# A change to a kernel

A Trainium2 kernel in raw Bass. Each change is traced through the code before it is run; then its result is given, and at the end why.

## The inputs

From the reference program:

~~~python
D_MODEL = 1024
BATCH = 1
SEQ = 1024
DEPTH = 1
DEC_BATCH = 8
DEC_SEQ = 8
PAST_LEN = 8192
PAGE_SIZE = 128
N_Q_HEADS = 8
N_KV_HEADS = 2
HEAD_DIM = 64
GQA_GROUP = N_Q_HEADS // N_KV_HEADS
ATT_WIDTH = N_Q_HEADS * HEAD_DIM
KV_WIDTH = N_KV_HEADS * HEAD_DIM
WINDOW = 128
ROPE_THETA = 500000.0
ROT_DIM = HEAD_DIM // 4
POOL_WINDOWS = (2, 4, 8, 16)
POOL_GROUPS = 4
POOL_WIDTH = D_MODEL - ATT_WIDTH
POOL_GROUP_DIM = POOL_WIDTH // POOL_GROUPS
POOL_STATE = 15
MIX_WIDTH = ATT_WIDTH + POOL_WIDTH
IN_WIDTH = ATT_WIDTH + 2 * KV_WIDTH + POOL_WIDTH
N_EXPERTS = 64
TOP_K = 8
N_EXPERT_GROUPS = 8
TOPK_GROUPS = 4
D_EXPERT = 256
D_SHARED = 256
ROUTED_SCALE = 2.5
EXPERT_BLOCK = 128
PLE_DIM = 256
EPS = 1e-6
kernel_name = 'hymba_swa_sink_pool_moe_ple_step'
_drawn_inputs = setup_inputs
def setup_inputs(seed: int = 0) -> dict:
    key = jax.random.key(seed)
    ks = jax.random.split(key, 32)
    def nrm(k, shape, scale):
        return jax.random.normal(k, shape, jnp.float32) * scale
    win = min(WINDOW, PAST_LEN)
    L = DEPTH
    return {
        'x_prompt': nrm(ks[0], (BATCH, SEQ, D_MODEL), 1.0),
        'x_sample': nrm(ks[1], (DEC_BATCH, DEC_SEQ, D_MODEL), 1.0),
        'cache_k': nrm(ks[2], (L, DEC_BATCH, win, N_KV_HEADS, HEAD_DIM), 1.0),
        'cache_v': nrm(ks[3], (L, DEC_BATCH, win, N_KV_HEADS, HEAD_DIM), 1.0),
        'state_pool': nrm(ks[4], (L, DEC_BATCH, POOL_STATE, POOL_WIDTH), 1.0),
        'p_prompt': nrm(ks[5], (L, BATCH, SEQ, PLE_DIM), 1.0),
        'p_sample': nrm(ks[6], (L, DEC_BATCH, DEC_SEQ, PLE_DIM), 1.0),
        'g_mix': 1.0 + nrm(ks[7], (L, D_MODEL), 0.02),
        'w_in': nrm(ks[8], (L, D_MODEL, IN_WIDTH), D_MODEL ** -0.5),
        'attn_sinks': nrm(ks[9], (L, N_Q_HEADS), 1.0),
        'w_pool': nrm(ks[10], (L, POOL_GROUPS, POOL_GROUP_DIM, POOL_GROUP_DIM), POOL_GROUP_DIM ** -0.5),
        'pool_scale': 1.0 + nrm(ks[11], (L, POOL_WIDTH), 0.1),
        'g_att_out': 1.0 + nrm(ks[12], (L, ATT_WIDTH), 0.02),
        'g_pool_out': 1.0 + nrm(ks[13], (L, POOL_WIDTH), 0.02),
        'w_out': nrm(ks[14], (L, MIX_WIDTH, D_MODEL), MIX_WIDTH ** -0.5),
        'g_ffn': 1.0 + nrm(ks[15], (L, D_MODEL), 0.02),
        'w_router': nrm(ks[16], (L, D_MODEL, N_EXPERTS), D_MODEL ** -0.5),
        'router_bias': nrm(ks[17], (L, N_EXPERTS), 0.01),
        'w_exp_gate': nrm(ks[18], (L, N_EXPERTS, D_MODEL, D_EXPERT), D_MODEL ** -0.5),
        'w_exp_up': nrm(ks[19], (L, N_EXPERTS, D_MODEL, D_EXPERT), D_MODEL ** -0.5),
        'w_exp_down': nrm(ks[20], (L, N_EXPERTS, D_EXPERT, D_MODEL), D_EXPERT ** -0.5),
        'w_sh_gate': nrm(ks[21], (L, D_MODEL, D_SHARED), D_MODEL ** -0.5),
        'w_sh_up': nrm(ks[22], (L, D_MODEL, D_SHARED), D_MODEL ** -0.5),
        'w_sh_down': nrm(ks[23], (L, D_SHARED, D_MODEL), D_SHARED ** -0.5),
        'g_ple': 1.0 + nrm(ks[24], (L, D_MODEL), 0.02),
        'w_ple_gate': nrm(ks[25], (L, D_MODEL, D_MODEL), D_MODEL ** -0.5),
        'w_ple_proj': nrm(ks[26], (L, PLE_DIM, D_MODEL), PLE_DIM ** -0.5),
        'g_final': 1.0 + nrm(ks[27], (D_MODEL,), 0.02),
    }
def setup_inputs(seed=0):
    import zlib
    import numpy as np
    out = dict(_drawn_inputs(seed))
    spreads = {}
    factors = {'g_ple': 154.406, 'g_final': 30.096}
    for name, (base, spread) in spreads.items():
        noise = np.random.default_rng([zlib.crc32(name.encode()), seed]).standard_normal(out[name].shape)
        drawn = base * np.exp(spread * noise) if base else spread * noise
        out[name] = jnp.asarray(drawn.astype(out[name].dtype))
    for name, factor in factors.items():
        out[name] = (out[name] * factor).astype(out[name].dtype)
    return out
~~~

## The kernel

This version passes the check below. Parts that the changes do not touch are left out, as marked.

~~~python
from contextlib import ExitStack
import numpy as np
import concourse.bass as bass
from concourse import mybir
F32 = mybir.dt.float32
F32R = mybir.dt.float32r
BF16 = mybir.dt.bfloat16
I32 = mybir.dt.int32
U32 = mybir.dt.uint32
ALU = mybir.AluOpType
ACT = mybir.ActivationFunctionType
AX = mybir.AxisListType
P = 128
D = 1024
SEQ = 1024
PROMPT_TILES = SEQ // P
SEQS = 8
STEPS = 8
NS = SEQS * STEPS
TILES = PROMPT_TILES + 1
SAMPLE = PROMPT_TILES
PAST = 8192
HEADS, KV_HEADS, HD = 8, 2, 64
GROUP = HEADS // KV_HEADS
ATT = HEADS * HD
KV = KV_HEADS * HD
POOL = D - ATT
IN_W = ATT + 2 * KV + POOL
K0, V0, U0 = ATT, ATT + KV, ATT + 2 * KV
WINDOW = 128
HALF = HD // 8
THETA = 500000.0
POOL_WINDOWS = (2, 4, 8, 16)
PG = len(POOL_WINDOWS)
PREFIX = 15
KC = D // P
E = 64
EG = 8
TOP = 8
TOP_GROUPS = 4
FE = 256
FC = FE // P
ROUTED_SCALE = 2.5
PLE = 256
EPS = 1e-6
SCALE = HD ** -0.5
NEG = -1e30
CAP = 212
ROUNDS = -(-(SEQ + NS) // CAP)
BLK = (P, CAP - P)
OVER_ROW = E * CAP
SPARE_ROW = OVER_ROW + (SEQ + NS) * TOP
Y_ROWS = SPARE_ROW + CAP
def after(eng, sem, value):
    if not (isinstance(value, int) and value <= 0):
        eng.wait_ge(sem, value)
def pool_after(pool, passed, sem, value):
    after(pool, sem, value)
    pool.sem_inc(passed, 1)
class Chain:
    def __init__(self, eng, sem):
        self.eng, self.sem, self.n = eng, sem, 0
    def did(self, ins):
        ins.then_inc(self.sem, 1)
        self.n += 1
    def wait(self):
        self.eng.wait_ge(self.sem, self.n)
    def clear(self):
        self.wait()
        self.eng.sem_clear(self.sem)
        self.n = 0
def rstd(own, pool, dst, src, width, half, ready):
    own.did(pool.tensor_scalar(dst, src, 1.0 / width, EPS, ALU.mult, ALU.add))
    own.wait()
    pool.tensor_tensor(dst, dst, half, ALU.pow).then_inc(ready, 1)
def build(nc, a, o, c):
    rows_dram = nc.dram_tensor("rows_dram", (TILES * P, D), F32, kind="Internal").ap()
    y_dram = nc.dram_tensor("y_dram", (Y_ROWS, D), F32, kind="Internal").ap()
    o_dram = nc.dram_tensor("o_dram", (4, P, HD), F32, kind="Internal").ap()
    with ExitStack() as ctx:
        def sb(name, shape, dt=F32):
            return ctx.enter_context(nc.sbuf_tensor(name, shape, dt))
        keep = dict(
            resid=sb("resid", [P, TILES, D]),
            ident=sb("ident", [P, P]),
            raw_g=sb("raw_g", [P, KC, FE]), raw_u=sb("raw_u", [P, KC, FE]), raw_d=sb("raw_d", [P, FC, D]),
            place=sb("place", [P, E + 2, TILES]),
            w8=sb("w8", [P, TILES, TOP]),
            slots=sb("slots", [P, TILES * TOP], I32),
            rounds=sb("rounds", [1, 1], I32),
            y_row=sb("y_row", [1, ROUNDS * E], I32),
            **{n: ctx.enter_context(nc.semaphore(n)) for n in ("g_ld", "u_ld", "d_ld", "passed")},
        )
        mixer(nc, a, o, c, keep, o_dram)
        router(nc, a, c, keep, rows_dram, y_dram)
        experts(nc, a, c, keep, rows_dram, y_dram)
        output(nc, a, o, keep, y_dram)
def mixer(nc, a, o, c, keep, o_dram):
    resid, ident = keep["resid"], keep["ident"]
    with ExitStack() as ctx:
        def sb(name, shape, dt=F32):
            return ctx.enter_context(nc.sbuf_tensor(name, shape, dt))
        def sem(name):
            return ctx.enter_context(nc.semaphore(name))
        w_in = sb("w_in", [P, KC, IN_W])
        w_out = sb("w_out", [P, KC, D])
        w_pool = sb("w_pool", [P, PG, P])
        g_mix = sb("g_mix", [P, D])
        g_mid = sb("g_mid", [P, D])
        p_scale = sb("p_scale", [P, POOL])
        sink = sb("sink", [P, HEADS])
        sink_s = sb("sink_s", [P, KV_HEADS])
        pick = sb("pick", [P, KV_HEADS, HEADS])
        picked = sb("picked", [P, KV_HEADS, HEADS])
        rope = sb("rope", [P, TILES, 2, HALF])
        amask = sb("amask", [P, 2, 2 * P])
        smask = sb("smask", [P, 2, P + NS])
        pmat = sb("pmat", [P, 3, PG, P])
        row = sb("row", [P, D])
        colT = sb("colT", [P, KC, P])
        z = sb("z", [P, IN_W])
        rt = sb("rt", [P, 4, HEADS + KV_HEADS, HALF])
        qT = sb("qT", [P, GROUP, P])
        kT = sb("kT", [P, 2 * P])
        v_prev = sb("v_prev", [P, KV])
        u_prev = sb("u_prev", [P, POOL])
        prob = sb("prob", [P, HEADS, 2 * P])
        probT = sb("probT", [P, HEADS, 2, P])
        dT = sb("dT", [P, PG, P])
        mix = sb("mix", [P, D])
        junk = sb("junk", [P, D], BF16)
        o_s = sb("o_s", [P, 4, HD])
        st = sb("st", [P, 8])
        half = sb("half", [P, 2])
        mx = sb("mx", [P, HEADS])
        m8 = sb("m8", [P, 3, HEADS])
        den = sb("den", [P, HEADS])
        rden = sb("rden", [P, HEADS])
        late = keep["raw_d"][:].rearrange("p f d -> p (f d)")
        vc = late[:, 0:SEQS * KV].rearrange("p (b k) -> p b k", b=SEQS)
        ustate = late[0:SEQS * PREFIX, 1024:1024 + POOL]
# ... lines 142 to 148 left out
        X = [ctx.enter_context(nc.psum_tensor(f"X{i}", [P, 512], F32)) for i in range(2)]
        Z = [ctx.enter_context(nc.psum_tensor(f"Z{i}", [P, 512], F32)) for i in range(2)]
        S = [ctx.enter_context(nc.psum_tensor(f"S{i}", [P, 512], F32)) for i in range(4)]
# ... lines 152 to 163 left out
        NCONST = 13
# ... lines 165 to 223 left out
        def _(pool):
            pool.memset(resid[NS:P, SAMPLE, :], 0.0).then_inc(zeroed, 1)
            pool.wait_ge(zeroed, 1)
            pool.memset(ident[:], 0.0).then_inc(ident_set, 1)
            pool.wait_ge(ident_set, 1)
            pool.affine_select(out=ident[:], in_=ident[:], compare_op=ALU.not_equal, fill=1.0, base=0,
                               pattern=[[-1, P]], channel_multiplier=1).then_inc(ident_set, 1)
            pool.memset(kT[:, 0:P], 0.0).then_inc(zeroed, 1)
            pool.memset(v_prev[:], 0.0).then_inc(zeroed, 1)
            pool.memset(u_prev[:], 0.0).then_inc(zeroed, 1)
            pool.memset(half[:], -0.5).then_inc(zeroed, 1)
            pool.wait_ge(zeroed, 5)
            own = Chain(pool, pool_own)
            def norms(t, n):
                pool_after(pool, keep["passed"], sumsq, t + 1)
                rstd(own, pool, st[0:n, 1:2], st[0:n, 0:1], D, half[0:n, 0:1], rstd_ready)
                pool_after(pool, keep["passed"], mix_sq, 2 * t + 2)
                rstd(own, pool, st[0:n, 4:6], st[0:n, 2:4], ATT, half[0:n, :], rstd_ready)
                own.clear()
            def keep_previous(t):
                pool_after(pool, keep["passed"], o_done, t + 1)
                pool.tensor_copy(kT[:, 0:P], kT[:, P:2 * P]).then_inc(prev_copied, 1)
                pool.tensor_copy(v_prev[:], z[:, V0:U0]).then_inc(prev_copied, 1)
                pool.tensor_copy(u_prev[:], z[:, U0:IN_W]).then_inc(prev_copied, 1)
            norms(0, P)
            keep_previous(0)
            with pool.Fori(1, PROMPT_TILES) as t:
                norms(t, P)
                keep_previous(t)
            norms(SAMPLE, NS)
        @block.tensor
        def _(pe):
            def transposes(t, n, ready, bank_free, done):
                pe.wait_ge(ready, t + 1)
                after(pe, bank_free, 2 * t)
                for b in range(2):
                    for k in range(4):
                        ins = pe.transpose(X[b][:, k * n:(k + 1) * n], row[0:n, (4 * b + k) * P:(4 * b + k + 1) * P],
                                           ident[0:n, 0:n])
                    ins.then_inc(done, 1)
# ... lines 264 to 384 left out
            def square_sum(t, n, src):
                act.activation(junk[0:n, :], src, ACT.Square, accum_out=st[0:n, 0:1]).then_inc(sumsq, 1)
            def col_copy(t, n, tr, ev):
                act.wait_ge(tr, 2 * t + 1)
                act.activation(colT[:, 0:4, 0:n], X[0][:, 0:4 * n].rearrange("p (k q) -> p k q", k=4),
                               ACT.Copy).then_inc(ev, 1)
# ... lines 391 to 400 left out
            def k_copy(t, n):
                act.wait_ge(qk_tr, t + 1)
                act.activation(kT[:, P:P + n], X[1][:, 0:n], ACT.Copy).then_inc(qk_ev, 1)
# ... lines 404 to 506 left out
            def pool_scale(t, n):
                dve.wait_ge(y_done, t + 1)
                dve.tensor_tensor(mix[0:n, ATT:D], X[0][0:n, :], p_scale[0:n, :], ALU.mult).then_inc(mix_raw, 1)
# ... lines 510 to 599 left out
def router(nc, a, c, keep, rows_dram, y_dram):
    resid, ident, place, w8, slots, rounds, y_row = (
        keep[n] for n in ("resid", "ident", "place", "w8", "slots", "rounds", "y_row"))
    LAST = TILES - 1
    with ExitStack() as ctx:
        def sb(name, shape, dt=F32):
            return ctx.enter_context(nc.sbuf_tensor(name, shape, dt))
        def sem(name):
            return ctx.enter_context(nc.semaphore(name))
# ... lines 609 to 641 left out
        prod = sb("prod", [P, TOP, E])
        maskf = sb("maskf", [P, E])
        maskb = sb("maskb", [P, E], BF16)
        sofar = sb("sofar", [P, E], BF16)
        pe_pos = sb("pe_pos", [P, E])
        sel8 = sb("sel8", [P, TOP])
        sums = sb("sums", [P, 2])
        tmp = sb("tmp", [P, 2, TILES * TOP])
        top = sb("top", [1, 2])
        cnt = sb("cnt", [1, 6, E])
        one_f = sb("one_f", [1, P])
        shift = sb("shift", [P, E])
        X = [ctx.enter_context(nc.psum_tensor(f"RX{i}", [P, 512], F32)) for i in range(2)]
        R, G, U, C = (ctx.enter_context(nc.psum_tensor(n, [P, 512], F32)) for n in ("RR", "RG", "RU", "RC"))
        Y = [ctx.enter_context(nc.psum_tensor(f"RY{i}", [P, 512], F32)) for i in range(2)]
        w_ld, sumsq, row_ready, row_st, x_tr, x_ev, r_done, g_done, u_done, e_ready, s_ready, h_ready, y_done = (
            sem(n) for n in ("w_ld2", "sumsq2", "row_ready", "row_st", "x_tr2", "x_ev2", "r_done", "g_done", "u_done",
                             "e_ready", "s_ready", "h_ready2", "y_done2"))
        y_added, mask_ready, placed, consts, count_done = (
            sem(n) for n in ("y_added", "mask_ready", "placed", "consts2", "count_done"))
        shift_ready, rounds_known, cleared = sem("shift_ready"), sem("rounds_known"), sem("cleared")
        dve_own, pool_own, rstd_ready = sem("dve_own_router"), sem("pool_own_router"), sem("rstd_ready2")
        block = ctx.enter_context(nc.Block())
        @block.sync
        def _(sp):
            for dst, src in ((g_ffn[:], a["g_ffn"][0:1, :].broadcast_to([P, D])),
                             (w_r[:], a["w_router"][0].rearrange("(p k) e -> p k e", k=KC)),
                             (s_gate[:], a["w_sh_gate"][0].rearrange("(p k) f -> p k f", k=KC)),
                             (s_up[:], a["w_sh_up"][0].rearrange("(p k) f -> p k f", k=KC)),
                             (s_down[:], a["w_sh_down"][0].rearrange("(f p) d -> p f d", p=P)),
                             (bias[:], a["router_bias"][0:1, :].broadcast_to([P, E])),
                             (tri_f[:], c["tri"]), (iota_e[:], c["iota_e"]), (valid[:], c["valid"])):
                sp.dma_start(dst, src).then_inc(w_ld, 16)
            sp.dma_start(keep["raw_d"][:], a["w_exp_down"][0, 0].rearrange("(f p) d -> p f d", p=P)).then_inc(
                keep["d_ld"], 16)
            with sp.Fori(0, TILES) as t:
                at = sp.snap(t * P)
                sp.wait_ge(row_ready, t + 1)
                sp.dma_start(rows_dram[bass.ds(at, P)], row[:]).then_inc(row_st, 16)
            sp.wait_ge(row_st, 16 * TILES)
            sp.wait_ge(rounds_known, 1)
            n_rounds = sp.value_load(rounds[0:1, 0:1], min_val=1, max_val=ROUNDS)
            with sp.If(n_rounds > 1):
                whole = (Y_ROWS - OVER_ROW) // P
                with sp.Fori(0, whole) as i:
                    at = sp.snap(i * P + OVER_ROW)
                    sp.dma_start(y_dram[bass.ds(at, P)], zero[:]).then_inc(cleared, 16)
                rest = Y_ROWS - OVER_ROW - whole * P
                sp.dma_start(y_dram[Y_ROWS - rest:Y_ROWS], zero[0:rest, :]).then_inc(cleared, 16)
                sp.wait_ge(cleared, 16 * whole + 16)
        @block.gpsimd
        def _(pool):
            pool.memset(ones[:], 1.0).then_inc(consts, 1)
            pool.memset(sofar[:], 0.0).then_inc(consts, 1)
            pool.memset(place[:, E:E + 2, :], 0.0).then_inc(consts, 1)
            pool.memset(half[:], -0.5).then_inc(consts, 1)
            pool.memset(zero[:], 0.0).then_inc(consts, 1)
            pool.wait_ge(consts, 5)
            own = Chain(pool, pool_own)
            with pool.Fori(0, TILES) as t:
                pool_after(pool, keep["passed"], sumsq, t + 1)
                rstd(own, pool, st[:, 2:3], st[:, 0:1], D, half[:], rstd_ready)
                own.clear()
        @block.tensor
        def _(pe):
            def tile(t):
                pe.wait_ge(row_ready, t + 1)
                after(pe, x_ev, 2 * t)
                for b in range(2):
                    for k in range(4):
                        ins = pe.transpose(X[b][:, k * P:(k + 1) * P], row[:, (4 * b + k) * P:(4 * b + k + 1) * P],
                                           ident[:])
                    ins.then_inc(x_tr, 1)
                pe.wait_ge(x_ev, 2 * t + 2)
                after(pe, s_ready, t)
                for k in range(KC):
                    ins = pe.matmul(R[:, 0:E], colT[:, k, :], w_r[:, k, :], start=(k == 0), stop=(k == KC - 1))
                ins.then_inc(r_done, 1)
                after(pe, h_ready, t)
                for bank, w, done in ((G, s_gate, g_done), (U, s_up, u_done)):
                    for f in range(FC):
                        for k in range(KC):
                            ins = pe.matmul(bank[:, f * P:(f + 1) * P], w[:, k, f * P:(f + 1) * P], colT[:, k, :],
                                            start=(k == 0), stop=(k == KC - 1))
                    ins.then_inc(done, 1)
                pe.wait_ge(mask_ready, t + 1)
                after(pe, placed, t)
                pe.matmul(C[:, 0:E], tri[:], maskb[:], start=True, stop=False)
                pe.matmul(C[:, 0:E], ones[:], sofar[:], start=False, stop=True).then_inc(count_done, 1)
                pe.wait_ge(h_ready, t + 1)
                after(pe, y_added, 2 * t)
                for half in range(2):
                    for f in range(FC):
                        ins = pe.matmul(Y[half][:], hid[:, f, :], s_down[:, f, half * 512:(half + 1) * 512],
                                        start=(f == 0), stop=(f == FC - 1))
                    ins.then_inc(y_done, 1)
            pe.wait_ge(w_ld, 16 * 9)
            pe.wait_ge(consts, 5)
            tile(0)
            with pe.Fori(1, TILES) as t:
                tile(t)
            pe.wait_ge(placed, TILES)
            pe.matmul(C[0:1, 0:E], ones[:, 0:1], sofar[:], start=True, stop=True).then_inc(count_done, 1)
            pe.wait_ge(shift_ready, 1)
            pe.matmul(C[:, 0:E], one_f[:], cnt[:, 5, :], start=True, stop=True).then_inc(count_done, 1)
        @block.scalar
        def _(act):
            def square_sum(t):
                act.activation(junk[:], resid[:, t, :], ACT.Square, accum_out=st[:, 0:1]).then_inc(sumsq, 1)
            def tile(t, then):
                act.wait_ge(x_tr, 2 * t + 1)
                act.activation(colT[:, 0:4, :], X[0][:].rearrange("p (k q) -> p k q", k=4),
                               ACT.Copy).then_inc(x_ev, 1)
                act.wait_ge(row_ready, t + 1)
                then()
                act.wait_ge(r_done, t + 1)
                act.activation(score[:], R[:, 0:E], ACT.Exp, scale=-1.0).then_inc(e_ready, 1)
                act.wait_ge(g_done, t + 1)
                act.activation(sg[:, 0, :], G[:, 0:FC * P], ACT.Exp, scale=-1.0).then_inc(e_ready, 1)
            square_sum(0)
            tile(0, lambda: square_sum(1))
            with act.Fori(1, LAST) as t:
                tile(t, lambda: square_sum(t + 1))
            tile(LAST, lambda: None)
        @block.vector
        def _(dve):
# ... lines 768 to 836 left out
            def places(t):
# ... lines 838 to 840 left out
                own.wait()
                own.did(dve.tensor_copy(place[:, 0:E, t], pe_pos[:]))
                own.did(dve.tensor_tensor(sofar[:], sofar[:], maskf[:], ALU.add))
                hot_sum(pe_pos[:], pos8[:, t, :])
                own.wait()
                dve.tensor_copy(sums[:, 0:1], sums[:, 1:2]).then_inc(placed, 1)
            def shared(t):
# ... lines 848 to 855 left out
                dve.tensor_tensor(hid[:].rearrange("p f q -> p (f q)"), sg[:, 1, :], U[:, 0:FC * P],
                                  ALU.mult).then_inc(h_ready, 1)
            def tile(t, then):
                dve.wait_ge(x_tr, 2 * t + 2)
# ... lines 860 to 870 left out
            dve.wait_ge(w_ld, 16 * 9)
            dve.wait_ge(consts, 5)
            own.did(dve.tensor_copy(tri[:], tri_f[:]))
            own.wait()
# ... lines 875 to 925 left out
            own.clear()
            dve.wait_ge(rounds_known, 1)
            n_rounds = dve.value_load(rounds[0:1, 0:1], min_val=1, max_val=ROUNDS)
            with dve.If(n_rounds > 1):
                for t in range(TILES):
                    own.did(dve.tensor_tensor(
                        hot[:], iota_e[:].rearrange("p (a e) -> p a e", a=1).broadcast_to([P, TOP, E]),
                        idx8[:, t, :].rearrange("p (k e) -> p k e", e=1).broadcast_to([P, TOP, E]), ALU.is_equal))
                    own.wait()
                    hot_sum(shift[:], sel8[:])
                    own.did(dve.tensor_scalar(v8[:], pos8[:, t, :], CAP + 0.5, None, ALU.is_gt))
                    own.wait()
                    own.did(dve.tensor_tensor(sel8[:], sel8[:], v8[:], ALU.mult))
                    own.wait()
                    own.did(dve.tensor_tensor(row_of[:, t * TOP:(t + 1) * TOP], row_of[:, t * TOP:(t + 1) * TOP],
                                              sel8[:], ALU.add))
                own.clear()
            own.did(dve.tensor_tensor(
                tmp[:, 1, :].rearrange("p (t k) -> p t k", k=TOP), row_of.rearrange("p (t k) -> p t k", k=TOP),
                valid[:].rearrange("p (t k) -> p t k", k=1).broadcast_to([P, TILES, TOP]), ALU.mult))
            own.wait()
            own.did(dve.tensor_copy(slots[:], tmp[:, 1, :]))
            own.wait()
def experts(nc, a, c, keep, rows_dram, y_dram):
    ident, place, rounds, y_row = (keep[n] for n in ("ident", "place", "rounds", "y_row"))
    raw = dict(g=keep["raw_g"], u=keep["raw_u"], d=keep["raw_d"])
    ld = dict(g=keep["g_ld"], u=keep["u_ld"], d=keep["d_ld"])
    with ExitStack() as ctx:
        def sb(name, shape, dt=F32):
            return ctx.enter_context(nc.sbuf_tensor(name, shape, dt))
        def sem(name):
            return ctx.enter_context(nc.semaphore(name))
        hi = {m: sb(f"hi_{m}", list(raw[m].shape), F32R) for m in "gud"}
        lo = {m: sb(f"lo_{m}", list(raw[m].shape), F32R) for m in "gud"}
        x_hi = sb("x_hi", [P, KC, CAP], F32R)
        x_lo = sb("x_lo", [P, KC, CAP], F32R)
        h_hi = sb("h_hi", [P, FC, CAP], F32R)
        h_lo = sb("h_lo", [P, FC, CAP], F32R)
        rows = sb("rows", [P, 2, D])
        y = sb("y", [P, 2, D])
        sig = sb("sig", [P, FC, CAP])
        h1 = sb("h1", [P, FC, CAP])
        h2 = sb("h2", [P, FC, CAP])
        hot = sb("hot_slots", [P, TILES, 2 * P], BF16)
        iota1_f = sb("iota1_f", [P, CAP])
        iota1 = sb("iota1", [P, CAP], BF16)
        tok_f = sb("tok_f", [P, TILES, 2])
        tok = sb("tok", [P, TILES, 2], BF16)
        idx = sb("idx", [P, 2], I32)
        idx_f = sb("idx_f", [P, 2])
        warm = sb("warm", [1, 2])
        GU = [ctx.enter_context(nc.psum_tensor(f"GU{i}", [P, 512], F32)) for i in range(2)]
        T = [ctx.enter_context(nc.psum_tensor(f"T{i}", [P, 512], F32)) for i in range(4)]
        Y = [ctx.enter_context(nc.psum_tensor(f"Y{i}", [P, 512], F32)) for i in range(2)]
        L = GU[0][:, 2 * CAP:2 * CAP + 4]
        hi_set = {m: sem(f"hi_set_{m}") for m in "gud"}
        lo_set = {m: sem(f"lo_set_{m}") for m in "gud"}
        consts, hot_ready, l_done, idx_ready, rows_ld, x_tr, x_hi_ev, x_lo_ev = (
            sem(n) for n in ("consts3", "hot_ready", "l_done", "idx_ready", "rows_ld", "x_tr3", "x_hi_ev", "x_lo_ev"))
        g_used, gu_done, sig_ready, h_ready, y_done, y_ev, y_st = (
            sem(n) for n in ("g_used", "gu_done", "sig_ready", "h_ready3", "y_done3", "y_ev", "y_st"))
        act_passed, warmed = sem("act_passed"), sem("warmed")
        dve_own, pool_on = sem("dve_own_experts"), sem("pool_on")
        NJ = E + 1
        NL = E + 2
        block = ctx.enter_context(nc.Block())
        def each_round(eng, body):
            n = eng.value_load(rounds[0:1, 0:1], min_val=1, max_val=ROUNDS)
            with eng.Fori(0, n) as r:
                body(r)
        @block.sync
        def _(sp):
            def load(e, m):
                for name, w in (("g", "w_exp_gate"), ("u", "w_exp_up"), ("d", "w_exp_down")):
                    src = a[w][0][bass.ds(e, 1)]
                    src = (src.rearrange("e (f p) d -> p (e f) d", p=P) if name == "d" else
                           src.rearrange("e (p k) f -> p (e k) f", k=KC))
                    sp.wait_ge(lo_set[name], m + 1)
                    sp.dma_start(raw[name][:], src).then_inc(ld[name], 16)
            sp.dma_start(iota1_f[:], c["iota1"]).then_inc(y_st, 16)
            sp.dma_start(tok_f[:], c["tok"]).then_inc(consts, 16)
            def one_round(r):
                with sp.Fori(0, E - 1) as n:
                    e = sp.snap(n + 1)
                    load(e, r * E + n)
                load(0, r * E + (E - 1))
            each_round(sp, one_round)
        @block.gpsimd
        def _(pool):
            pool.memset(hot[:, :, CAP:2 * P], 0.0).then_inc(pool_on, 1)
            pool.memset(warm[:], 0.0).then_inc(pool_on, 1)
            def one_round(r):
                with pool.Fori(0, NL) as k:
                    pool_after(pool, keep["passed"], idx_ready, r * NL + k + 2)
                    pool_after(pool, keep["passed"], x_tr, 4 * (r * NJ + k) + 1)
                    for b in range(2):
                        pool.indirect_dma_start(
                            out=rows[0:BLK[b], b, :], out_offset=None, in_=rows_dram[:, :],
                            in_offset=bass.IndirectOffsetOnAxis(ap=idx[0:BLK[b], b:b + 1], axis=0),
                        ).then_inc(rows_ld, 16)
                pool_after(pool, keep["passed"], rows_ld, 32 * NL * r + 32 * NL)
            each_round(pool, one_round)
        @block.tensor
        def _(pe):
            def three(out, lhs, rhs, first, last):
                for i, (x, w) in enumerate(((0, 0), (0, 1), (1, 0))):
                    ins = pe.matmul(out, lhs[x], rhs[w], start=first and i == 0, stop=last and i == 2)
                return ins
            def make_list(j, used=None):
                pe.wait_ge(hot_ready, j + 1)
                pe.wait_ge(idx_ready, j + 1)
                if used is not None:
                    pe.wait_ge(h_ready, used)
                for b in range(2):
                    for t in range(TILES):
                        ins = pe.matmul(L[:, 2 * b:2 * b + 2], hot[:, t, b * P:(b + 1) * P], tok[:, t, :],
                                        start=(t == 0), stop=(t == TILES - 1))
                ins.then_inc(l_done, 1)
            def transposes(j, gathered):
                pe.wait_ge(rows_ld, 32 * gathered)
                for i in range(4):
                    bank = T[i]
                    if i == 0:
                        pe.wait_ge(x_lo_ev, 4 * j + 1)
                    for k in range(2):
                        for b in range(2):
                            ins = pe.transpose(bank[:, k * CAP + b * P:k * CAP + b * P + BLK[b]],
                                               rows[0:BLK[b], b, (2 * i + k) * P:(2 * i + k + 1) * P],
                                               ident[0:BLK[b], 0:BLK[b]])
                    ins.then_inc(x_tr, 1)
            def gate_up(m):
                for mat, off in (("g", 0), ("u", CAP)):
                    pe.wait_ge(lo_set[mat], m + 1)
                    for f in range(FC):
                        for k in range(KC):
                            w = slice(f * P, (f + 1) * P)
                            ins = three(GU[f][:, off:off + CAP], (hi[mat][:, k, w], lo[mat][:, k, w]),
                                        (x_hi[:, k, :], x_lo[:, k, :]), k == 0, k == KC - 1)
                        if mat == "u":
                            ins.then_inc(gu_done, 1)
                    if mat == "g":
                        ins.then_inc(g_used, 1)
            def down(m):
                pe.wait_ge(lo_set["d"], m + 1)
                for q in range(4):
                    b, half = divmod(q, 2)
                    rows_b = slice(b * P, b * P + BLK[b])
                    cols = slice(half * 512, (half + 1) * 512)
                    pe.wait_ge(y_ev, 4 * m + q + 1)
                    for f in range(FC):
                        if q == 0:
                            pe.wait_ge(h_ready, 2 * m + f + 1)
                        ins = three(Y[half][0:BLK[b], :], (h_hi[:, f, rows_b], h_lo[:, f, rows_b]),
                                    (hi["d"][:, f, cols], lo["d"][:, f, cols]), f == 0, f == FC - 1)
                    ins.then_inc(y_done, 1)
            pe.wait_ge(consts, 16)
            pe.wait_ge(pool_on, 1)
            def one_round(r):
                make_list(r * NL)
                transposes(r * NJ, r * NL + 1)
                make_list(r * NL + 1)
                with pe.Fori(0, E) as n:
                    pe.wait_ge(x_lo_ev, 4 * (r * NJ + n) + 5)
                    pe.wait_ge(idx_ready, r * NL + n + 3)
                    gate_up(r * E + n)
                    transposes(r * NJ + n + 1, r * NL + n + 2)
                    make_list(r * NL + n + 2, 2 * (r * E + n) + 2)
                    down(r * E + n)
            each_round(pe, one_round)
        @block.scalar
        def _(act):
            def split_hi(name, m, parts=1, part=0):
                n = raw[name].shape[1] // parts
                w = slice(part * n, (part + 1) * n)
                ins = act.activation(hi[name][:, w, :], raw[name][:, w, :], ACT.Copy)
                if part == parts - 1:
                    ins.then_inc(hi_set[name], 1)
            def x_parts(j):
                for i in range(4):
                    act.wait_ge(x_tr, 4 * j + i + 2)
                    act.activation(x_hi[:, 2 * i:2 * i + 2, :], T[i][:, 0:2 * CAP].rearrange(
                        "p (k q) -> p k q", k=2), ACT.Copy).then_inc(x_hi_ev, 1)
            act.sem_inc(x_tr, 1)
            act.sem_inc(y_ev, 1)
            act.wait_ge(pool_on, 2)
            for name in "gud":
                act.wait_ge(ld[name], 16)
                split_hi(name, 0)
            def copy_out(m, q):
                b, half = divmod(q, 2)
                act.wait_ge(y_done, 4 * m + q + 1)
                act.activation(y[0:BLK[b], b, half * 512:(half + 1) * 512], Y[half][0:BLK[b], :],
                               ACT.Copy).then_inc(y_ev, 1)
            def store(first, m, b):
                at = act.snap(first + b * P)
                act.wait_ge(y_ev, 4 * m + 2 * b + 4)
                act.dma_start(y_dram[bass.ds(at, BLK[b])], y[0:BLK[b], b, :]).then_inc(y_st, 16)
            def one_round(r):
                x_parts(r * NJ)
                with act.Fori(0, E) as n:
                    m = r * E + n
                    j = r * NJ + n + 1
                    first = act.value_load(y_row[0:1, bass.ds(m, 1)], min_val=0, max_val=SPARE_ROW)
                    act.activation(warm[:], warm[:], ACT.Sigmoid).then_inc(warmed, 1)
                    act.wait_ge(ld["g"], 16 * m + 32)
                    act.wait_ge(g_used, m + 1)
                    split_hi("g", m + 1)
                    for f in range(FC):
                        act.wait_ge(gu_done, 2 * m + f + 1)
                        act.activation(sig[:, f, :], GU[f][:, 0:CAP], ACT.Sigmoid).then_inc(sig_ready, 1)
                    x_parts(j)
                    act.wait_ge(ld["u"], 16 * m + 32)
                    split_hi("u", m + 1)
                    act.wait_ge(y_st, 32 * m + 16)
                    copy_out(m, 0)
                    copy_out(m, 1)
                    store(first, m, 0)
                    copy_out(m, 2)
                    copy_out(m, 3)
                    store(first, m, 1)
                    act.wait_ge(ld["d"], 16 * m + 32)
                    split_hi("d", m + 1)
                act.wait_ge(y_st, 32 * E * r + 32 * E + 16)
                act.sem_inc(act_passed, 1)
            each_round(act, one_round)
        @block.vector
        def _(dve):
            own = Chain(dve, dve_own)
            def split_lo(name, m):
                dve.wait_ge(hi_set[name], m + 1)
                dve.tensor_tensor(lo[name][:], raw[name][:], hi[name][:].bitcast(F32),
                                  ALU.subtract).then_inc(lo_set[name], 1)
            def one_hot(j, e):
                dve.wait_ge(l_done, j + 1)
                dve.tensor_tensor(hot[:, :, 0:CAP],
                                  iota1[:].rearrange("p (a s) -> p a s", a=1).broadcast_to([P, TILES, CAP]),
                                  place[:, e, :].rearrange("p (t a) -> p t a", a=1).broadcast_to([P, TILES, CAP])
                                  if isinstance(e, int) else
                                  place[:, bass.ds(e, 1), :].rearrange("p a t -> p t a").broadcast_to(
                                      [P, TILES, CAP]),
                                  ALU.is_equal).then_inc(hot_ready, 1)
            def to_index(j):
                dve.wait_ge(l_done, j + 2)
                own.did(dve.tensor_reduce(idx_f[:], L.rearrange("p (b a) -> p b a", a=2), AX.X, ALU.add))
                own.wait()
                dve.tensor_copy(idx[:], idx_f[:]).then_inc(idx_ready, 1)
            def x_parts(j):
                for i in range(4):
                    w = slice(2 * i, 2 * i + 2)
                    dve.wait_ge(x_hi_ev, 4 * j + i + 1)
                    dve.tensor_tensor(x_lo[:, w, :], T[i][:, 0:2 * CAP].rearrange("p (k q) -> p k q", k=2),
                                      x_hi[:, w, :].bitcast(F32), ALU.subtract).then_inc(x_lo_ev, 1)
            def hidden(m, f):
                dve.wait_ge(sig_ready, 2 * m + f + 1)
                own.did(dve.tensor_tensor(h1[:, f, :], sig[:, f, :], GU[f][:, 0:CAP], ALU.mult))
                own.wait()
                own.did(dve.tensor_tensor(h2[:, f, :], h1[:, f, :], GU[f][:, CAP:2 * CAP], ALU.mult))
                own.wait()
                own.did(dve.tensor_copy(h_hi[:, f, :], h2[:, f, :]))
                own.wait()
                dve.tensor_tensor(h_lo[:, f, :], h2[:, f, :], h_hi[:, f, :].bitcast(F32),
                                  ALU.subtract).then_inc(h_ready, 1)
            dve.sem_inc(l_done, 1)
            dve.sem_inc(idx_ready, 1)
            dve.sem_inc(x_lo_ev, 1)
            dve.sem_inc(y_ev, 1)
            dve.wait_ge(consts, 16)
            dve.wait_ge(y_st, 16)
            own.did(dve.tensor_copy(iota1[:], iota1_f[:]))
            own.did(dve.tensor_copy(tok[:], tok_f[:]))
            own.clear()
            for name in "gud":
                split_lo(name, 0)
            def one_round(r):
                one_hot(r * NL, 0)
                to_index(r * NL)
                one_hot(r * NL + 1, 1)
                x_parts(r * NJ)
                to_index(r * NL + 1)
                own.clear()
                with dve.Fori(0, E) as n:
                    m = r * E + n
                    one_hot(r * NL + n + 2, dve.snap(n + 2))
                    split_lo("g", m + 1)
                    hidden(m, 0)
                    hidden(m, 1)
                    x_parts(r * NJ + n + 1)
                    split_lo("u", m + 1)
                    to_index(r * NL + n + 2)
                    split_lo("d", m + 1)
                    own.clear()
                dve.wait_ge(rows_ld, 32 * NL * r + 32 * NL)
                own.did(dve.tensor_scalar(place[:], place[:], -float(CAP), None, ALU.add))
                own.clear()
            each_round(dve, one_round)
def output(nc, a, o, keep, y_dram):
    resid, ident, w8, slots = (keep[n] for n in ("resid", "ident", "w8", "slots"))
    LAST = TILES - 1
    with ExitStack() as ctx:
        def sb(name, shape, dt=F32):
            return ctx.enter_context(nc.sbuf_tensor(name, shape, dt))
        def sem(name):
            return ctx.enter_context(nc.semaphore(name))
        w_gate = sb("w_gate", [P, KC, D])
        w_proj = sb("w_proj", [P, PLE // P, D])
        ple = sb("ple", [P, TILES, PLE])
        g_ple = sb("g_ple", [P, D])
        g_fin = sb("g_fin", [P, D])
        yk = sb("yk", [P, TOP, D])
        idx = sb("idx_k", [P, TOP], I32)
        wk = sb("wk", [P, TOP])
        ple_t = sb("ple_t", [P, PLE])
        row = sb("row4", [P, D])
        colT = sb("colT4", [P, KC, P])
        pT = sb("pT", [P, PLE // P, P])
        gate = sb("gate", [P, D])
        inj = sb("inj", [P, D])
        out = sb("out", [P, D])
        junk = sb("junk4", [P, D], BF16)
        st = sb("st4", [P, 8])
        half = sb("half4", [P, 1])
        X = [ctx.enter_context(nc.psum_tensor(f"OX{i}", [P, 512], F32)) for i in range(2)]
        XP = ctx.enter_context(nc.psum_tensor("OXP", [P, 512], F32))
        J = [ctx.enter_context(nc.psum_tensor(f"OJ{i}", [P, 512], F32)) for i in range(2)]
        G = [ctx.enter_context(nc.psum_tensor(f"OG{i}", [P, 512], F32)) for i in range(2)]
        w_ld, zeroed, idx_ready, wk_ready, added, sumsq, row_ready, x_tr, x_ev = (
            sem(n) for n in ("w_ld4", "zeroed4", "idx_ready4", "wk_ready", "added4", "sumsq4", "row_ready4", "x_tr4",
                             "x_ev4"))
        p_ready, p_tr, p_ev, j_done, g_done, g_ready, injected, fin_sq, out_ready, out_st = (
            sem(n) for n in ("p_ready4", "p_tr", "p_ev", "j_done", "g_done4", "g_ready", "injected", "fin_sq",
                             "out_ready", "out_st"))
        y_ld = [sem(f"y_ld{k}") for k in range(TOP)]
        dve_own = sem("dve_own_output")
        pool_own, rstd_ready, fin_ready = sem("pool_own_output"), sem("rstd_ready4"), sem("fin_ready")
        block = ctx.enter_context(nc.Block())
        @block.sync
        def _(sp):
            sp.dma_start(g_ple[:], a["g_ple"][0:1, :].broadcast_to([P, D])).then_inc(w_ld, 16)
            sp.dma_start(ple[:, 0:PROMPT_TILES, :], a["p_prompt"][0, 0].rearrange("(t p) d -> p t d", p=P)).then_inc(
                w_ld, 16)
            sp.dma_start(ple[0:NS, SAMPLE, :], a["p_sample"][0].rearrange("b s d -> (b s) d")).then_inc(w_ld, 16)
            sp.dma_start(w_proj[:], a["w_ple_proj"][0].rearrange("(f p) d -> p f d", p=P)).then_inc(w_ld, 16)
            sp.dma_start(w_gate[:], a["w_ple_gate"][0].rearrange("(p k) n -> p k n", k=KC)).then_inc(w_ld, 16)
            sp.dma_start(g_fin[:], a["g_final"].rearrange("(a d) -> a d", a=1).broadcast_to([P, D])).then_inc(w_ld, 16)
            with sp.Fori(0, PROMPT_TILES) as t:
                at = sp.snap(t * P)
                sp.wait_ge(out_ready, t + 1)
                sp.dma_start(o["y_prompt"][0][bass.ds(at, P)], out[:]).then_inc(out_st, 16)
            sp.wait_ge(out_ready, TILES)
            sp.dma_start(o["y_sample"].rearrange("b s d -> (b s) d"), out[0:NS, :]).then_inc(out_st, 16)
            sp.wait_ge(out_st, 16 * TILES)
        @block.gpsimd
        def _(pool):
            pool.memset(ple[NS:P, SAMPLE, :], 0.0).then_inc(zeroed, 1)
            pool.wait_ge(zeroed, 1)
            n_rounds = pool.value_load(keep["rounds"][0:1, 0:1], min_val=1, max_val=ROUNDS)
            def tile(t):
                pool_after(pool, keep["passed"], added, TOP * t)
                pool.tensor_copy(idx[:], slots[:, bass.ds(t * TOP, TOP)]).then_inc(idx_ready, 1)
                pool.tensor_copy(wk[:], w8[:, t, :]).then_inc(wk_ready, 1)
                pool_after(pool, keep["passed"], idx_ready, t + 1)
                for several, table in ((n_rounds < 2, y_dram[0:OVER_ROW, :]), (n_rounds > 1, y_dram[:, :])):
                    with pool.If(several):
                        for k in range(TOP):
                            pool.indirect_dma_start(
                                out=yk[:, k, :], out_offset=None, in_=table,
                                in_offset=bass.IndirectOffsetOnAxis(ap=idx[:, k:k + 1], axis=0)).then_inc(y_ld[k], 16)
                pool_after(pool, keep["passed"], p_tr, t)
                pool.tensor_copy(ple_t[:], ple[:, t, :]).then_inc(p_ready, 1)
            pool.memset(half[:], -0.5).then_inc(zeroed, 1)
            pool.wait_ge(zeroed, 2)
            pool.wait_ge(w_ld, 16 * 6)
            own = Chain(pool, pool_own)
            def norm_in(t):
                pool_after(pool, keep["passed"], sumsq, t + 1)
                rstd(own, pool, st[:, 1:2], st[:, 0:1], D, half[:], rstd_ready)
            def norm_out(t):
                pool_after(pool, keep["passed"], fin_sq, t + 1)
                rstd(own, pool, st[:, 5:6], st[:, 4:5], D, half[:], fin_ready)
                own.clear()
            tile(0)
            norm_in(0)
            own.clear()
            with pool.Fori(0, LAST) as t:
                tile(t + 1)
                norm_in(t + 1)
                norm_out(t)
            norm_out(LAST)
        @block.tensor
        def _(pe):
            def tile(t):
                pe.wait_ge(p_ready, t + 1)
                after(pe, p_ev, t)
                for f in range(PLE // P):
                    ins = pe.transpose(XP[:, f * P:(f + 1) * P], ple_t[:, f * P:(f + 1) * P], ident[:])
                ins.then_inc(p_tr, 1)
                pe.wait_ge(row_ready, t + 1)
                after(pe, x_ev, 2 * t)
                for b in range(2):
                    for k in range(4):
                        ins = pe.transpose(X[b][:, k * P:(k + 1) * P], row[:, (4 * b + k) * P:(4 * b + k + 1) * P],
                                           ident[:])
                    ins.then_inc(x_tr, 1)
                pe.wait_ge(p_ev, t + 1)
                after(pe, injected, 2 * t)
                for half in range(2):
                    for f in range(PLE // P):
                        ins = pe.matmul(J[half][:], pT[:, f, :], w_proj[:, f, half * 512:(half + 1) * 512],
                                        start=(f == 0), stop=(f == PLE // P - 1))
                    ins.then_inc(j_done, 1)
                pe.wait_ge(x_ev, 2 * t + 2)
                after(pe, g_ready, 2 * t)
                for half in range(2):
                    for k in range(KC):
                        ins = pe.matmul(G[half][:], colT[:, k, :], w_gate[:, k, half * 512:(half + 1) * 512],
                                        start=(k == 0), stop=(k == KC - 1))
                    ins.then_inc(g_done, 1)
            pe.wait_ge(w_ld, 16 * 6)
            tile(0)
            with pe.Fori(1, TILES) as t:
                tile(t)
        @block.scalar
        def _(act):
            def square_sum(t):
                act.wait_ge(added, TOP * t + TOP)
                act.activation(junk[:], resid[:, t, :], ACT.Square, accum_out=st[:, 0:1]).then_inc(sumsq, 1)
            def tile(t, then):
                act.wait_ge(p_tr, t + 1)
                act.activation(pT[:].rearrange("p f q -> p (f q)"), XP[:, 0:PLE], ACT.Copy).then_inc(p_ev, 1)
                act.wait_ge(x_tr, 2 * t + 1)
                act.activation(colT[:, 0:4, :], X[0][:].rearrange("p (k q) -> p k q", k=4),
                               ACT.Copy).then_inc(x_ev, 1)
                then()
                for half in range(2):
                    act.wait_ge(g_done, 2 * t + half + 1)
                    act.activation(gate[:, half * 512:(half + 1) * 512], G[half][:], ACT.Sigmoid).then_inc(g_ready, 1)
                act.wait_ge(injected, 2 * t + 2)
                act.activation(junk[:], resid[:, t, :], ACT.Square, accum_out=st[:, 4:5]).then_inc(fin_sq, 1)
            square_sum(0)
            tile(0, lambda: square_sum(1))
            with act.Fori(1, LAST) as t:
                tile(t, lambda: square_sum(t + 1))
            tile(LAST, lambda: None)
        @block.vector
        def _(dve):
            own = Chain(dve, dve_own)
            def gather_sum(t):
                dve.wait_ge(wk_ready, t + 1)
                for k in range(TOP):
                    dve.wait_ge(y_ld[k], 16 * (t + 1))
                    if k:
                        dve.wait_ge(added, TOP * t + k)
                    dve.scalar_tensor_tensor(out=resid[:, t, :], in0=yk[:, k, :], scalar=wk[:, k:k + 1],
                                             in1=resid[:, t, :], op0=ALU.mult, op1=ALU.add).then_inc(added, 1)
            def norm(t):
                dve.wait_ge(rstd_ready, t + 1)
                dve.scalar_tensor_tensor(out=row[:].rearrange("p (k q) -> p q k", k=KC),
                                         in0=resid[:, t, :].rearrange("p (q k) -> p q k", k=KC), scalar=st[:, 1:2],
                                         in1=g_ple[:].rearrange("p (q k) -> p q k", k=KC),
                                         op0=ALU.mult, op1=ALU.mult).then_inc(row_ready, 1)
            def tile(t, then):
                dve.wait_ge(x_tr, 2 * t + 2)
                dve.tensor_copy(colT[:, 4:8, :], X[1][:].rearrange("p (k q) -> p k q", k=4)).then_inc(x_ev, 1)
                then()
                for half in range(2):
                    w = slice(half * 512, (half + 1) * 512)
                    dve.wait_ge(g_ready, 2 * t + half + 1)
                    dve.wait_ge(j_done, 2 * t + half + 1)
                    own.did(dve.tensor_tensor(inj[:, w], gate[:, w], J[half][:], ALU.mult))
                    own.wait()
                    dve.tensor_tensor(resid[:, t, w], resid[:, t, w], inj[:, w], ALU.add).then_inc(injected, 1)
                dve.wait_ge(fin_ready, t + 1)
                after(dve, out_st, 16 * t)
                dve.scalar_tensor_tensor(out=out[:], in0=resid[:, t, :], scalar=st[:, 5:6], in1=g_fin[:],
                                         op0=ALU.mult, op1=ALU.mult).then_inc(out_ready, 1)
                own.clear()
            dve.wait_ge(w_ld, 16 * 6)
            dve.wait_ge(zeroed, 1)
            gather_sum(0)
            norm(0)
            def following(t):
                gather_sum(t + 1)
                norm(t + 1)
            tile(0, lambda: following(0))
            with dve.Fori(1, LAST) as t:
                tile(t, lambda: following(t))
            tile(LAST, lambda: None)
def constants():
# ... lines 1414 to 1464 left out
OUTS = {
# ... lines 1466 to 1471 left out
def kernel(**inputs):
# ... lines 1473 to 1476 left out
    def declare(prefix, named):
        aps = {}
        for name, x in named.items():
            x = np.ascontiguousarray(x)
            arrays[f"{prefix}_{name}"] = x
            aps[name] = nc.dram_tensor(f"{prefix}_{name}", x.shape, mybir.dt.from_np(x.dtype),
# ... lines 1483 to 1486 left out
    o = {name: nc.dram_tensor(f"out_{name}", shape, F32, kind="ExternalOutput").ap() for name, shape in OUTS.items()}
# ... lines 1488 to 1491 left out
~~~

## The check

Each version is built for the chip and then run in the instruction-level simulator with its race detector on. The run must end, and the outputs must be finite and agree with the reference within bounds. A version can fail by a data race, a semaphore race, a deadlock, NaN or inf, wrong values, a read of memory that it has not written, or a refusal by the build. The simulator fills memory that was never written with NaN and refuses most reads of bytes that still belong to an earlier tile. The race detector takes semaphore waits and drains, with what follows from them, as order. Queue order serves between TensorE's matmuls and transposes, except in the row-tile case below; on another engine it does not order a compute instruction's write after an earlier compute instruction's read, whatever the distance. It also counts as data races, when nothing orders them, two engines on one PSUM bank and 32-partition quadrant, reads included; two matmuls from different row tiles of one tiling mode into one bank and quadrant; and two Pool instructions in which different Q7 cores both read or both write the same 16 partitions, the cores being counted from each operand's start partition. A wait on an engine's compute instruction covers its earlier compute instructions. Most reads of SBUF or PSUM bytes last written under another tensor's name are refused, padding included.

## Change 1, to the kernel above

~~~diff
--- before.py
+++ after.py
@@ -84,7 +84,7 @@
             resid=sb("resid", [P, TILES, D]),
             ident=sb("ident", [P, P]),
             raw_g=sb("raw_g", [P, KC, FE]), raw_u=sb("raw_u", [P, KC, FE]), raw_d=sb("raw_d", [P, FC, D]),
-            place=sb("place", [P, E + 2, TILES]),
+            place=sb("place", [P, E + 3, TILES]),
             w8=sb("w8", [P, TILES, TOP]),
             slots=sb("slots", [P, TILES * TOP], I32),
             rounds=sb("rounds", [1, 1], I32),
@@ -693,7 +693,7 @@
         def _(pool):
             pool.memset(ones[:], 1.0).then_inc(consts, 1)
             pool.memset(sofar[:], 0.0).then_inc(consts, 1)
-            pool.memset(place[:, E:E + 2, :], 0.0).then_inc(consts, 1)
+            pool.memset(place[:, E:E + 3, :], 0.0).then_inc(consts, 1)
             pool.memset(half[:], -0.5).then_inc(consts, 1)
             pool.memset(zero[:], 0.0).then_inc(consts, 1)
             pool.wait_ge(consts, 5)
@@ -977,7 +977,7 @@
         GU = [ctx.enter_context(nc.psum_tensor(f"GU{i}", [P, 512], F32)) for i in range(2)]
         T = [ctx.enter_context(nc.psum_tensor(f"T{i}", [P, 512], F32)) for i in range(4)]
         Y = [ctx.enter_context(nc.psum_tensor(f"Y{i}", [P, 512], F32)) for i in range(2)]
-        L = GU[0][:, 2 * CAP:2 * CAP + 4]
+        L = T[3][:, 2 * CAP:2 * CAP + 4]
         hi_set = {m: sem(f"hi_set_{m}") for m in "gud"}
         lo_set = {m: sem(f"lo_set_{m}") for m in "gud"}
         consts, hot_ready, l_done, idx_ready, rows_ld, x_tr, x_hi_ev, x_lo_ev = (
@@ -988,6 +988,7 @@
         dve_own, pool_on = sem("dve_own_experts"), sem("pool_on")
         NJ = E + 1
         NL = E + 2
+        NH = E + 3
         block = ctx.enter_context(nc.Block())
         def each_round(eng, body):
             n = eng.value_load(rounds[0:1, 0:1], min_val=1, max_val=ROUNDS)
@@ -1031,11 +1032,10 @@
                 for i, (x, w) in enumerate(((0, 0), (0, 1), (1, 0))):
                     ins = pe.matmul(out, lhs[x], rhs[w], start=first and i == 0, stop=last and i == 2)
                 return ins
-            def make_list(j, used=None):
-                pe.wait_ge(hot_ready, j + 1)
+            def make_list(j, h, rows_read):
+                pe.wait_ge(hot_ready, h + 1)
                 pe.wait_ge(idx_ready, j + 1)
-                if used is not None:
-                    pe.wait_ge(h_ready, used)
+                pe.wait_ge(x_lo_ev, rows_read)
                 for b in range(2):
                     for t in range(TILES):
                         ins = pe.matmul(L[:, 2 * b:2 * b + 2], hot[:, t, b * P:(b + 1) * P], tok[:, t, :],
@@ -1081,15 +1081,14 @@
             pe.wait_ge(consts, 16)
             pe.wait_ge(pool_on, 1)
             def one_round(r):
-                make_list(r * NL)
+                make_list(r * NL, r * NH, 4 * r * NJ + 1)
                 transposes(r * NJ, r * NL + 1)
-                make_list(r * NL + 1)
+                make_list(r * NL + 1, r * NH + 1, 4 * r * NJ + 5)
                 with pe.Fori(0, E) as n:
                     pe.wait_ge(x_lo_ev, 4 * (r * NJ + n) + 5)
-                    pe.wait_ge(idx_ready, r * NL + n + 3)
                     gate_up(r * E + n)
+                    make_list(r * NL + n + 2, r * NH + n + 2, 4 * (r * NJ + n) + 5)
                     transposes(r * NJ + n + 1, r * NL + n + 2)
-                    make_list(r * NL + n + 2, 2 * (r * E + n) + 2)
                     down(r * E + n)
             each_round(pe, one_round)
         @block.scalar
@@ -1202,18 +1201,21 @@
                 one_hot(r * NL + 1, 1)
                 x_parts(r * NJ)
                 to_index(r * NL + 1)
+                one_hot(r * NL + 2, 2)
                 own.clear()
                 with dve.Fori(0, E) as n:
                     m = r * E + n
-                    one_hot(r * NL + n + 2, dve.snap(n + 2))
+                    following = dve.snap(n + 3)
                     split_lo("g", m + 1)
                     hidden(m, 0)
                     hidden(m, 1)
                     x_parts(r * NJ + n + 1)
                     split_lo("u", m + 1)
                     to_index(r * NL + n + 2)
+                    one_hot(r * NL + n + 3, following)
                     split_lo("d", m + 1)
                     own.clear()
+                dve.wait_ge(hot_ready, NH * r + NH)
                 dve.wait_ge(rows_ld, 32 * NL * r + 32 * NL)
                 own.did(dve.tensor_scalar(place[:], place[:], -float(CAP), None, ALU.add))
                 own.clear()
~~~

### Trace

1. Hunks in diff order.
 - `place` grows from [P, 66, 9] to [P, 67, 9], 36 bytes more per partition.
 - The Pool memset covers `place[:, 64:67, :]`.
 - `L` moves from columns 424:428 of `GU[0]` to columns 424:428 of `T[3]`.
 - `NH = 67` counts `hot_ready` increments per round.
 - `make_list` takes a hot index `h` and an `x_lo_ev` value, and loses its `h_ready` wait.
 - The PE round places `make_list` between `gate_up` and `transposes`, and drops the `idx_ready` wait before `gate_up`.
 - DVE builds the first three one-hots in the prologue and then one-hot n+3 in trip n, after `to_index`. A wait on `hot_ready` precedes the `place` update.

2. Space and shape. The printed mixer tensors give 142,544 bytes and `keep` gives 66,444, together 208,988; with 36 more, 209,024. The usable size is about 212,992, so 3,968 remain. Lines 142 to 148 are left out and may add to this, so the mixer total is not complete. The experts scope is about 93,596 + 66,480 = 160,076, far below. Nothing printed overruns.

3. Who writes `place` column 66? The memset does, under that name, and DVE waits `consts, 5` in the router. `dve.snap(n + 3)` reaches 66 at n=63, inside 67. Its value is 0, then -212, -424 in later rounds. The iota contents are in the left-out constants, but columns 64 and 65 carry the same filler, and the one-hot built from 66 is never multiplied by anything.

4. Counts of `hot_ready`. A round makes 3 + 64 = 67 increments.
 - r=0: lists 0 and 1 wait 1 and 2.
 - Trip n=0 waits h+1 = 3, met by `one_hot(2, 2)`.
 - n=30 waits 33, met by the one-hot of trip 29 (3+30).
 - n=63 waits 66, met by trip 62.
 - The 67th is unused. Round 1 starts with h=67 and waits 68, its own first one-hot. Nothing is off by one.

5. Can `hot` be overwritten while PE reads it? `l_done` starts at 1, and list k completes at k+2. In trip n, `one_hot(r*NL+n+3)` waits r*NL+n+4, which is list r*NL+n+2. For n=63 that is list r*NL+65, the last of the round. The next round's first one-hot overwrites the unused one, on the same engine. `dve.wait_ge(hot_ready, NH*r+NH)` has then seen that write complete. The same wait protects `place` from being changed under the last one-hot's read, and `own.clear()` orders the changed `place` before the next read.

6. Does `make_list` hit bank `T[3]` while ACT or DVE reads it? `x_lo_ev` starts at 1. In trip n it waits 4*(r*NJ+n)+5, meaning all four parts of x set r*NJ+n are subtracted.
 - n=0, r=0: 5; n=63: 257.
 - Each DVE part waits for ACT's `x_hi_ev`, so ACT's read of `T[3]` is finished too.
 - Prologue values are 1 and 5 for r=0, and 261 and 265 for r=1; 261 = 1 + 4*65 closes the previous round.

7. Is the previous `L` read before it is rewritten? `make_list(j)` waits `idx_ready` j+1. With the initial increment, `to_index(k)` yields k+2, so j+1 is `to_index(j-1)`. Its copy follows the reduce over `L` through `own.wait()`. Closed in every trip and across rounds, and the dropped wait value n+3 is the same one `make_list` now makes.

8. Transposes now run between list and index read. Can PE write `T[3]` while DVE reduces `L`?
 - In trip n DVE runs `x_parts(r*NJ+n+1)` before `to_index(r*NL+n+2)`. Its part 3 waits `x_hi_ev` 4j+4. ACT's part 3 waits `x_tr` 4j+5, which is all four transposes done, including the one into `T[3]`. No bank overlap.
 - Prologue: `transposes(r*NJ)` waits `rows_ld` for gather 0, which Pool issues only after `idx_ready` r*NL+2, hence after `to_index(r*NL)` has read `L`.
 - `to_index(r*NL+1)` has no transpose after its list: PE goes on to `gate_up`, in the GU banks, and the next list waits for `idx_ready`.

9. Do the transposes destroy `L`? They write columns 0:424; `L` is 424:428, inside the 512-column bank. Per the Trainium skill's PSUM page, `first_mm` clears bits over the bank and not data, so the sums stay readable. In the other direction, a starting list matmul clears bits for columns whose transposed data has already been read. No accumulation group in `T[3]` is open at either moment: the list ends with `stop` before the transposes are issued, and PE matmuls complete in order.

10. Removed `h_ready` wait: is `GU` still safe? The next `gate_up` waits for `x_lo_ev` of x set r*NJ+n+1. DVE issues those parts after `hidden(m,0)` and `hidden(m,1)`, so the wait covers both reads of GU; ACT's sigmoid reads precede through `sig_ready`. The list no longer touches `GU[0]`, so it cannot collide with `hidden`. `down` keeps its own `h_ready` waits 2m+1 and 2m+2, and `h_hi` is rewritten only after `gu_done` of the next expert, issued after `down`.

11. `idx`, `idx_f` and `rows`. `to_index(r*NL+n+2)` writes `idx` after `x_parts`, which follows transposes that waited on gather n+1, so Pool's use of `idx` is over. `idx_f` is reduced again only after an `l_done` whose list waited for the earlier copy's `idx_ready`. `rows` is gathered anew only after `x_tr` 4*(r*NJ+k)+1. The last gather k=65 needs `idx_ready` r*NL+67, given at n=63.

12. Is there a cycle? Trip 0: PE needs x set 0 and loaded weights, then list 2 needs hot 3, idx 3 and x 5, all from the DVE prologue. The transposes need gather 1, enabled by idx 3. ACT then takes x set 1, DVE follows, finds `l_done` 4 already set, writes idx 4 and hot 4. `split_lo("d")` waits on ACT after `down(0)`, whose inputs are ready. The DVE prologue's `one_hot(2)` needs `l_done` 3, list 1, which needs hot 2, idx 2 and x 5, all earlier on DVE. No cycle, and trip 63 repeats this with nothing left pending.

13. Other semaphores and operands. `own` counts 2 in the prologue and 7 per trip, cleared after waiting. `hot_ready`, `idx_ready` and `x_lo_ev` rise only from DVE. The reduce has one PSUM input, legal for VectorE, and the list and transposes all start at partition 0 with contraction above 64, so no separate row tiles meet in `T[3]`.

14. Weighing. The riskiest access is DVE reading `L` from the bank PE transposes into. It is closed by `act.wait_ge(x_tr, 4 * j + i + 2)` through `x_hi_ev` on one side and `pe.wait_ge(idx_ready, j + 1)` on the other. No fault was found; the incomplete mixer space sum is the small residue. The forecast is that the version passes.

Verdict before the run: it passes the check (chance of passing: 91 in 100).

### Result

The version passed the check.

## Why change 1 passed

A near version failed with a data race:

~~~text
RaceCondition: Single-core race (core 0)
WRITE(place) without proper synchronization with prior op READ(place) which is DVE instruction #1918, but this WRITE is only synchronized with DVE instructions through #1917.
Prior Instruction I-2633 : DVE TensorTensor out=[dt.bfloat16@hot_slots_set:[[2304, 128], [256, 9], [1, 212]]] in=[dt.bfloat16@iota1_set:[[212, 128], [0, 9], [1, 212]], dt.float32@place_set:R[DVE_tmp_2640][[603, 128], [1, 9], [0, 212]]] op=AluOpType.is_equal  update:S[hot_ready]++1
[cut]
~~~

From that version to this one:

~~~diff
--- before.py
+++ after.py
@@ -1216,4 +1216,5 @@
                     split_lo("d", m + 1)
                     own.clear()
+                dve.wait_ge(hot_ready, NH * r + NH)
                 dve.wait_ge(rows_ld, 32 * NL * r + 32 * NL)
                 own.did(dve.tensor_scalar(place[:], place[:], -float(CAP), None, ALU.add))
~~~

The easiest break is the end of a round. The change puts `one_hot(r * NL + n + 3, following)` after `to_index`, so the last one-hot, reading `place` column 66, is followed only by `split_lo("d", m + 1)`. Then `own.did(dve.tensor_scalar(place[:], place[:], -float(CAP), None, ALU.add))` writes all of `place`. `own.clear()` covers seven increments per trip, the last on the reduce in `to_index`, before that one-hot. `dve.wait_ge(rows_ld, ...)` reaches back through Pool's `idx_ready` wait to the `idx` copy.

The message fits: the read is DVE #1918, a TensorTensor that updates `hot_ready`, and the write is synchronized only through #1917, likely that copy. The one added line, `dve.wait_ge(hot_ready, NH * r + NH)`, waits for the 67th increment of the round, made by that read.

The deciding rule is the check's: queue order on this engine does not order a write after an earlier read. The Trainium skill's Vector page measures same-engine read-after-write only, so it does not show that the near version would fail on a chip. In the kernel before the change the one-hot stood first in the trip, and the `own.wait()` calls in `hidden` covered it.

The trace in hindsight. The forecast was right. Step 5 decided it: it ties the new `hot_ready` wait to the last one-hot's read of `place` and the update after it. Step 14 ranks the `T[3]` bank as riskiest, while the near version's run shows the `place` update. Step 2 rests partly on left-out mixer lines and step 3 on the left-out iota contents. The pass settles the space doubt: the build took the extra 36 bytes.

To carry over. When a read is moved later in a VectorE loop, past the last instruction that the engine's own counter covers, check that a write after the loop to the same tensor waits, directly or through another engine that has waited for it, for an increment made by the moved read itself or by a later compute instruction of VectorE, or follows an explicit drain.
